# Thirteenth seven-product slot in the first half of the down projection, with its sums and difference schedule, and deferred splitting of the gate sums

A Trainium2 kernel in Tile, reviewed for correctness before it was run.

## The reference

~~~python
import jax, jax.numpy as jnp
from jax import lax
import numpy as np
D_MODEL = 2048
BATCH = 1
SEQ = 256
DEPTH = 1
RET_HEADS = 4
RET_HEAD_DIM = 256
RET_WIDTH = RET_HEADS * RET_HEAD_DIM
RET_CHUNK = 128
RET_ROPE_THETA = 10000.0
MOBA_HEADS = 8
MOBA_HEAD_DIM = 128
MOBA_WIDTH = MOBA_HEADS * MOBA_HEAD_DIM
MOBA_BLOCK = 256
MOBA_TOPK = 3
MOBA_Q_CHUNK = 64
ROPE_THETA = 500000.0
ROT_DIM = MOBA_HEAD_DIM // 4
D_FF = 5632
CONV_WIDTH = 3
EPS = 1e-6
IN_SIZES = (RET_WIDTH, RET_WIDTH, RET_WIDTH, RET_WIDTH,
            MOBA_WIDTH, MOBA_WIDTH, MOBA_WIDTH,
            D_MODEL, D_MODEL)
IN_TOTAL = sum(IN_SIZES)
kernel_name = "hybrid_retention_moba_convffn"
def rmsnorm(x, w):
    xf = x.astype(jnp.float32)
    y = xf * lax.rsqrt(jnp.mean(xf * xf, axis=-1, keepdims=True) + EPS)
    return (y * w.astype(jnp.float32)).astype(x.dtype)
def rotary(x, rot_dim, theta):
    S = x.shape[1]
    pos = jnp.arange(S, dtype=jnp.float32)
    inv_freq = jnp.asarray(theta, jnp.float32) ** (-jnp.arange(0, rot_dim, 2, dtype=jnp.float32) / rot_dim)
    ang = pos[:, None] * inv_freq[None, :]
    cos = jnp.cos(ang)[None, :, None, :]
    sin = jnp.sin(ang)[None, :, None, :]
    xr = x[..., :rot_dim].astype(jnp.float32)
    x1, x2 = jnp.split(xr, 2, axis=-1)
    rot = jnp.concatenate([x1 * cos - x2 * sin, x2 * cos + x1 * sin], axis=-1).astype(x.dtype)
    return jnp.concatenate([rot, x[..., rot_dim:]], axis=-1)
def retention(q, k, v):
    B, S, H, dk = q.shape
    dv = v.shape[-1]
    C = RET_CHUNK
    N = S // C
    q = q.astype(jnp.float32)
    k = k.astype(jnp.float32) * (dk ** -0.5)
    v = v.astype(jnp.float32)
    log_g = jnp.log1p(-jnp.exp2(-5.0 - jnp.arange(H, dtype=jnp.float32)))
    i = jnp.arange(C, dtype=jnp.float32)
    diff = i[:, None] - i[None, :]
    causal = diff >= 0
    decay = jnp.where(causal[None], jnp.exp(log_g[:, None, None] * jnp.where(causal, diff, 0.0)[None]), 0.0)
    xi = jnp.exp(log_g[:, None] * (i[None, :] + 1.0))
    zeta = jnp.exp(log_g[:, None] * (C - 1.0 - i[None, :]))
    g_chunk = jnp.exp(log_g * C)
    def to_chunks(t):
        return t.reshape(B, N, C, H, t.shape[-1]).transpose(1, 0, 3, 2, 4)
    def step(state, xs):
        qc, kc, vc = xs
        scores = jnp.einsum('bhqd,bhkd->bhqk', qc, kc) * decay[None]
        inner = jnp.einsum('bhqk,bhkd->bhqd', scores, vc)
        cross = jnp.einsum('bhqd,bhde->bhqe', qc, state) * xi[None, :, :, None]
        new_state = state * g_chunk[None, :, None, None] + jnp.einsum(
            'bhkd,bhke->bhde', kc * zeta[None, :, :, None], vc)
        return new_state, inner + cross
    init = jnp.zeros((B, H, dk, dv), jnp.float32)
    _, out = lax.scan(step, init, (to_chunks(q), to_chunks(k), to_chunks(v)))
    return out.transpose(1, 0, 3, 2, 4).reshape(B, S, H, dv)
def moba_attention(q, k, v):
    B, S, H, d = q.shape
    dtype = q.dtype
    BS = MOBA_BLOCK
    Cq = MOBA_Q_CHUNK
    NB = -(-S // BS)
    S_pad = NB * BS
    NQ = S // Cq
    topk = min(MOBA_TOPK, NB)
    scale = d ** -0.5
    qh = q.transpose(0, 2, 1, 3)
    pad = ((0, 0), (0, 0), (0, S_pad - S), (0, 0))
    kb = jnp.pad(k.transpose(0, 2, 1, 3), pad).reshape(B, H, NB, BS, d)
    vb = jnp.pad(v.transpose(0, 2, 1, 3), pad).reshape(B, H, NB, BS, d)
    kmean = jnp.mean(kb.astype(jnp.float32), axis=3)
    q_all = qh.reshape(B, H, NQ, Cq, d).transpose(0, 2, 1, 3, 4).reshape(B * NQ, H, Cq, d)
    b_idx = jnp.repeat(jnp.arange(B, dtype=jnp.int32), NQ)
    n_idx = jnp.tile(jnp.arange(NQ, dtype=jnp.int32), B)
    hh = jnp.arange(H)[:, None, None]
    def step(args):
        qc, b, n = args
        kb_b, vb_b, km_b = kb[b], vb[b], kmean[b]
        q0 = n * Cq
        cb = q0 // BS
        qpos = q0 + jnp.arange(Cq)
        bscore = jnp.einsum('hqd,hnd->hqn', qc.astype(jnp.float32), km_b)
        past = jnp.arange(NB) < cb
        bscore = jnp.where(past[None, None, :], bscore, -jnp.inf)
        _, idx = lax.top_k(bscore, topk)
        valid = idx < cb
        k_sel = kb_b[hh, idx]
        v_sel = vb_b[hh, idx]
        s_sel = jnp.einsum('hqd,hqnkd->hqnk', qc, k_sel, preferred_element_type=jnp.float32) * scale
        s_sel = jnp.where(valid[..., None], s_sel, -jnp.inf).reshape(H, Cq, topk * BS)
        k_own = lax.dynamic_index_in_dim(kb_b, cb, axis=1, keepdims=False)
        v_own = lax.dynamic_index_in_dim(vb_b, cb, axis=1, keepdims=False)
        s_own = jnp.einsum('hqd,hkd->hqk', qc, k_own, preferred_element_type=jnp.float32) * scale
        kpos = cb * BS + jnp.arange(BS)
        s_own = jnp.where((kpos[None, :] <= qpos[:, None])[None], s_own, -jnp.inf)
        p = jax.nn.softmax(jnp.concatenate([s_sel, s_own], axis=-1), axis=-1).astype(dtype)
        p_sel = p[..., :topk * BS].reshape(H, Cq, topk, BS)
        p_own = p[..., topk * BS:]
        o = jnp.einsum('hqnk,hqnkd->hqd', p_sel, v_sel) + jnp.einsum('hqk,hkd->hqd', p_own, v_own)
        return o.astype(dtype)
    out = lax.map(step, (q_all, b_idx, n_idx))
    return out.reshape(B, NQ, H, Cq, d).transpose(0, 1, 3, 2, 4).reshape(B, S, H * d)
def causal_dwconv(u, w, b):
    S = u.shape[1]
    up = jnp.pad(u, ((0, 0), (CONV_WIDTH - 1, 0), (0, 0)))
    y = b
    for j in range(CONV_WIDTH):
        y = y + w[j] * up[:, j:j + S]
    return y
def setup_inputs(seed: int = 0) -> dict:
    key = jax.random.key(seed)
    ks = jax.random.split(key, 14)
    f32 = jnp.float32
    def normal(k, shape, scale):
        return jax.random.normal(k, shape, f32) * scale
    def gain(k, shape):
        return 1.0 + 0.05 * jax.random.normal(k, shape, f32)
    return {
        "x": jax.random.normal(ks[0], (BATCH, SEQ, D_MODEL), f32),
        "attn_norm_w": gain(ks[1], (DEPTH, D_MODEL)),
        "w_in": normal(ks[2], (DEPTH, D_MODEL, IN_TOTAL), D_MODEL ** -0.5),
        "ret_norm_w": gain(ks[3], (DEPTH, RET_WIDTH)),
        "w_ret_up": normal(ks[4], (DEPTH, RET_WIDTH, D_MODEL), RET_WIDTH ** -0.5),
        "w_moba_up": normal(ks[5], (DEPTH, MOBA_WIDTH, D_MODEL), MOBA_WIDTH ** -0.5),
        "w_out": normal(ks[6], (DEPTH, D_MODEL, D_MODEL), D_MODEL ** -0.5),
        "ffn_norm_w": gain(ks[7], (DEPTH, D_MODEL)),
        "w_ffn_up": normal(ks[8], (DEPTH, D_MODEL, 2 * D_FF), D_MODEL ** -0.5),
        "conv_w": normal(ks[9], (DEPTH, CONV_WIDTH, 2 * D_FF), CONV_WIDTH ** -0.5),
        "conv_b": normal(ks[10], (DEPTH, 2 * D_FF), 0.01),
        "w_ffn_down": normal(ks[11], (DEPTH, D_FF, D_MODEL), D_FF ** -0.5),
        "final_norm_w": gain(ks[12], (D_MODEL,)),
    }
def reference(x, attn_norm_w, w_in, ret_norm_w, w_ret_up, w_moba_up, w_out,
              ffn_norm_w, w_ffn_up, conv_w, conv_b, w_ffn_down, final_norm_w):
    B, S, _ = x.shape
    split_at = [int(s) for s in np.cumsum(IN_SIZES)[:-1]]
    for l in range(DEPTH):
        h = rmsnorm(x, attn_norm_w[l])
        proj = h @ w_in[l]
        rq, rk, rv, rg, mq, mk, mv, g_ret, g_moba = jnp.split(proj, split_at, axis=-1)
        rq = rotary(rq.reshape(B, S, RET_HEADS, RET_HEAD_DIM), RET_HEAD_DIM, RET_ROPE_THETA)
        rk = rotary(rk.reshape(B, S, RET_HEADS, RET_HEAD_DIM), RET_HEAD_DIM, RET_ROPE_THETA)
        rv = rv.reshape(B, S, RET_HEADS, RET_HEAD_DIM)
        o_ret = retention(rq, rk, rv)
        o_ret = o_ret * lax.rsqrt(jnp.mean(o_ret * o_ret, axis=-1, keepdims=True) + EPS)
        o_ret = o_ret.reshape(B, S, RET_WIDTH).astype(x.dtype) * ret_norm_w[l]
        o_ret = jax.nn.silu(rg) * o_ret
        mq = rotary(mq.reshape(B, S, MOBA_HEADS, MOBA_HEAD_DIM), ROT_DIM, ROPE_THETA)
        mk = rotary(mk.reshape(B, S, MOBA_HEADS, MOBA_HEAD_DIM), ROT_DIM, ROPE_THETA)
        mv = mv.reshape(B, S, MOBA_HEADS, MOBA_HEAD_DIM)
        o_moba = moba_attention(mq, mk, mv)
        merged = jax.nn.sigmoid(g_ret) * (o_ret @ w_ret_up[l]) + jax.nn.sigmoid(g_moba) * (o_moba @ w_moba_up[l])
        x = x + merged @ w_out[l]
        h2 = rmsnorm(x, ffn_norm_w[l])
        up = causal_dwconv(h2 @ w_ffn_up[l], conv_w[l], conv_b[l])
        a, b = jnp.split(up, 2, axis=-1)
        x = x + (jax.nn.silu(a) * b) @ w_ffn_down[l]
    return rmsnorm(x, final_norm_w)
_drawn_inputs = setup_inputs
def setup_inputs(seed=0):
    import zlib
    import numpy as np
    out = dict(_drawn_inputs(seed))
    spreads = {}
    factors = {'ret_norm_w': 3.491, 'conv_b': 8.0}
    for name, (base, spread) in spreads.items():
        noise = np.random.default_rng([zlib.crc32(name.encode()), seed]).standard_normal(out[name].shape)
        drawn = base * np.exp(spread * noise) if base else spread * noise
        out[name] = __import__('jax').numpy.asarray(drawn.astype(out[name].dtype))
    for name, factor in factors.items():
        out[name] = (out[name] * factor).astype(out[name].dtype)
    return out
~~~

## The kernel before

This version passed the check below.

Parts that the change does not touch are left out, as marked.

~~~python
import functools
from contextlib import ExitStack
import numpy as np
import concourse.bass as bass
import concourse.tile as tile
from concourse import mybir
from concourse._compat import with_exitstack
F32 = mybir.dt.float32
F32R = mybir.dt.float32r
AF = mybir.ActivationFunctionType
OP = mybir.AluOpType
AX = mybir.AxisListType
PSUM = bass.MemoryType.PSUM
P = 128
S = 256
NT = S // P
D = 2048
KD = D // P
RH, RD = 4, 256
MH, MD = 8, 128
DFF = 5632
NFB = DFF // P
CW = 512
EPS = 1e-6
MASKED = -1e30
V_ATTN, V_RET, V_FFN, V_CONV = 0, 16, 24, 40
NVEC = V_CONV + 4 * 2 * NFB
RAW_BUFS, PART_BUFS = 5, 4
def pieces_in():
# ... lines 30 to 32 left out
    mk, mv = mq + mw, mq + 2 * mw
    gr = mq + 3 * mw
    gm = gr + D
    out = []
    for hg in range(2):
        for hp in range(2):
            h = 4 * hg + 2 * hp
            out.append(("mqk", h, [(b + MD * x, MD) for x in (h, h + 1) for b in (mk, mq)]))
            if hp == 0:
                out.append(("mv", hg, [(mv + CW * hg, CW)]))
    for hg in range(2):
        vg = [("rv", hg, [(rv + CW * hg, CW)]), ("rg", hg, [(rg + CW * hg, CW)])]
        qk = [("rqk", h, [(rk + RD * h, RD), (rq + RD * h, RD)]) for h in (2 * hg, 2 * hg + 1)]
        out += qk + vg if hg else vg + qk
    gates = [(("gr", c, [(gr + CW * c, CW)]), ("gm", c, [(gm + CW * c, CW)])) for c in range(D // CW)]
    return out, gates
def plan():
    first, gates = pieces_in()
    groups = [(k, n, "w_in", cols, D) for k, n, cols in first]
    for c in range(D // CW):
        for k, n, cols in gates[c]:
            groups.append((k, n, "w_in", cols, D))
        groups.append(("um", c, "w_moba_up", [(CW * c, CW)], MH * MD))
        groups.append(("ur", c, "w_ret_up", [(CW * c, CW)], RH * RD))
    for c in range(D // CW):
        groups.append(("wo", c, "w_out", [(CW * c, CW)], D))
    for f in range(0, NFB, 2):
        cols = [(b + P * x, P) for x in (f, f + 1) for b in (0, DFF)]
        groups.append(("up", f, "w_ffn_up", cols, D))
    for c in range(D // CW):
        groups.append(("dn", c, "w_ffn_down", [(CW * c, CW)], DFF))
    return groups
SEVEN = ((4, 5, 7, 8, 9, 11, 12, 13, 15, 16, 17, 19), (1, 2, 3, 4, 6, 7, 8, 10, 11, 12, 14, 15, 16))
SEVEN_K = ((0, 1, 2, 3, 4, 5, 6, 7, 8, 9, 10, 11), (4, 5, 8, 9, 11, 7, 10, 0, 1, 2, 3, 6, 12))
IN_PLACE = (4, 7, 11, 15, 19, 23, 32, 36)
SUMS_IN_UP = (6, 10, 12, 14, 18, 20, 22, 24, 28, 32, 36, 38, 40)
SUMS_FROM = {1: (1, "xb2"), 2: (2, "xb1"), 3: (3, "xb1"), 5: (4, "q1"), 6: (5, "q1"), 7: (6, "ua"), 8: (7, "wa"),
             10: (8, "xb1"), 11: (9, "xb1"), 12: (10, "xb2"), 14: (11, "ua"), 27: (0, "q1"), 28: (1, "q1"),
             30: (2, "ua"), 31: (3, "wa"), 33: (6, "xb2"), 35: (12, "ua")}
RELOADS, WEIGHTS_AT = (13, 16, 34, 36), 15
PAD = 8
SEVEN_GATES, SEVEN_OUT = ((4, 5, 6),) + ((0, 1, 3, 4, 6),) * 2 + ((0, 1, 2, 4, 5, 6),), ((3, 5), (1, 2, 4))
GATES_AT, SUMS_AT_ONCE = 56, (4, 12, 15, 18, 24, 27, 30, 36, 40, 51, 53, 57, 60)
SUMS_IN_GATES = (0, 9, 33)
PREPARED_AT = (5, 19, 23, 27, 31, 33, 35, 38, 42, 46, 51)
def paired(first, where, n):
    rest = list(range(len(where), n))
    out = []
    for i in range(n):
        k = where.index(i) if i in where else rest.pop(0)
        out.append((i in where, [(g, k) for g in first]))
    return out
def middle():
    out = []
    for c in range(D // CW):
        out += paired([("gr", c), ("gm", c)], SEVEN_GATES[c], KD // 2)
        for g in (("um", c), ("ur", c)):
            out += [(False, [(g, k), (g, k + 1)]) for k in (0, 2)]
    for p in range(2):
        out += paired([("wo", 2 * p), ("wo", 2 * p + 1)], SEVEN_OUT[p], KD // 2)
    return out
def down():
    out = []
    for p, where in enumerate(SEVEN):
        c = 2 * p
        rest = list(range(len(where), NFB // 4 * 2))
        for i in range(NFB // 2):
            if p == 1 and i == NFB // 2 - 4:
                for d in (c, c + 1):
                    out += [(False, [(rest[j], d), (rest[j + 1], d)]) for j in (0, 2)]
                break
            k = SEVEN_K[p][where.index(i)] if i in where else rest.pop(0)
            out.append((i in where, [(k, c), (k, c + 1)]))
    return out
@with_exitstack
def block(ctx: ExitStack, tc: tile.TileContext, a):
    nc = tc.nc
    groups = plan()
    sb = ctx.enter_context(tc.tile_pool(name="sb", bufs=1))
    rp = ctx.enter_context(tc.tile_pool(name="rp", bufs=1, side="right"))
    wp = ctx.enter_context(tc.tile_pool(name="wp", bufs=1))
    wq = ctx.enter_context(tc.tile_pool(name="wq", bufs=1))
    ps = ctx.enter_context(tc.tile_pool(name="ps", bufs=1, space=PSUM))
    banks = ExitStack()
    spare = {"att": banks.enter_context(tc.tile_pool(name="psa", bufs=1, space=PSUM))}
    px = ctx.enter_context(tc.tile_pool(name="px", bufs=1))
    left, right = ExitStack(), ExitStack()
    dr = ctx.enter_context(tc.tile_pool(name="dr", bufs=1, space=bass.MemoryType.DRAM))
    above = ExitStack()
    ctx.enter_context(tc.manual_schedule())
    def pool(stack, name, side="left"):
        return stack.enter_context(tc.tile_pool(name=name, bufs=1, side=side))
# ... lines 125 to 133 left out
    for kind, n, _, _, rows in groups:
        if kind == "gr" and n == 0:
            order += [at_half[g] + k for _, two in middle() for g, k in two]
        if kind == "up" or len(order) < at_half["gr", 0]:
            order += range(at_half[kind, n], at_half[kind, n] + rows // 256)
    order += [at_half["dn", c] + k for _, two in down() for k, c in two]
    down_at = n_halves // 2 - NFB
    ready = [GATES_AT + i for i, (seven, two) in enumerate(middle())
             if seven and i not in SUMS_AT_ONCE]
    assert len(ready) == len(PREPARED_AT)
    ready += [down_at + i for i, (seven, _) in enumerate(down()) if seven and i not in IN_PLACE]
    ready = {2 * i: j for j, i in enumerate(ready)}
    differences = dr.tile([len(ready), P, 4 * CW], F32, name="differences")
    sums_kept = dr.tile([len(SUMS_IN_UP), P, 2 * CW], F32, name="sums_kept")
# ... lines 148 to 167 left out
    def load(n, *some):
        if n < n_halves:
            if n not in raws:
                raws[n] = rp.tile([P, 2 * CW], F32, name="raw", bufs=RAW_BUFS)
# ... lines 172 to 178 left out
    def get_gate(j):
        if j < len(PREPARED_AT):
            if j == 0:
                got.extend(two_of(rt.tile([P, 2, 3, CW], F32, name="got", tag="p", bufs=1)))
# ... lines 183 to 192 left out
    def part(n, *some):
        if n < n_halves:
            if n not in parts:
                parts[n] = [wp.tile([P, 2 * CW], F32R, name=x, bufs=PART_BUFS) for x in ("whi", "wlo")]
            for w in some or spans(n):
                split2(parts[n][0][:, w], parts[n][1][:, w], raws[n][:, w])
            if not some or some[0] == spans(n)[-1]:
                raws.pop(n)
                load(n + RAW_BUFS)
    def split2(hi, lo, full, scale=None):
        if scale is None:
            nc.scalar.activation(hi, full, AF.Copy)
            nc.vector.tensor_sub(lo, full, f32(hi))
        else:
            nc.scalar.activation(hi, full, AF.Copy, scale=scale)
            nc.vector.scalar_tensor_tensor(lo, full, scale, f32(hi), op0=OP.mult, op1=OP.subtract)
    stream, between = [], []
    def mm(out, a, b, to=between, **kw):
        to.append(lambda: nc.tensor.matmul(out, a, b, **kw))
    def mm3(out, ah, al, bh, bl, start, stop, **kw):
        mm(out, ah, bh, start=start, stop=False, **kw)
        mm(out, ah, bl, start=False, stop=False, **kw)
        mm(out, al, bh, start=False, stop=stop, **kw)
    def all3(products):
        for bank, edges, ah, al, bh, bl in products:
# ... lines 218 to 223 left out
    def flip(out, full):
        between.append(lambda: nc.tensor.transpose(out, full, ident))
    def issue():
        middle = len(stream) // 2
# ... lines 228 to 231 left out
    def att(name):
        return spare["att"].tile([P, 512], F32, name=name, tag="att", bufs=4)
    def first_pair():
        return ps.tile([P, 2, 512], F32, name="acc", bufs=2)
    def second_pair():
        if "up" not in spare:
            banks.close()
            spare.pop("att")
            spare["up"] = banks.enter_context(tc.tile_pool(name="psu", bufs=1, space=PSUM))
        return spare["up"].tile([P, 2, 512], F32, name="acc2", bufs=2)
# ... lines 242 to 245 left out
    def rsqrt(name, ss, n):
        nt = ss.shape[1]
        ms = sb.tile([P, nt], F32, name=name + "ms", bufs=2)
        nc.vector.tensor_scalar(ms, ss, 1.0 / n, EPS, op0=OP.mult, op1=OP.add)
        r = sb.tile([P, nt], F32, name=name, bufs=2)
        nc.gpsimd.tensor_tensor(r, ms, mhalf[:, :nt], op=OP.pow)
        return r
    def across(r):
        t = att("across")
        for j in range(NT):
            mm(t[:, j * P:(j + 1) * P], r[:, j:j + 1].to_broadcast([P, P]), ident, start=True, stop=True)
        return t[:, :S]
    tasks = []
    def spawn(task, *args, after=0):
        def stages():
            for _ in range(after):
                yield
            rest = task(*args)
            if rest is not None:
                yield from rest
        tasks.append(stages())
    def run_tasks():
        for g in list(tasks):
# ... lines 269 to 272 left out
    sb.tile([P, PAD], F32, name="pad")
    vec = sb.tile([P, NVEC], F32, name="vec")
    ident = sb.tile([P, P], F32, name="ident")
    early = sb.tile([P, 1], F32, name="early")
    nc.gpsimd.memset(early, 1.0)
    mhalf = sb.tile([P, NT], F32, name="mhalf")
    nc.gpsimd.memset(mhalf, -0.5)
    xtiles = []
    for i, n in enumerate((4, 4, 2, 6)):
        x = px.tile([P, n, 2, S], F32R, name=f"xb{i}", bufs=1)
# ... lines 283 to 285 left out
    ot = {k: px.tile([P, 8, S], F32R, name="ot" + k) for k in ("rh", "rl", "mh", "ml")}
# ... lines 287 to 293 left out
    def load_x(k, n=4):
        if k % 8 == 0:
            x = big["xt"][k // 8] = wq.tile([P, 2, D // 2], F32, name="xt", tag=f"q{k // 8}", bufs=1)
# ... lines 297 to 304 left out
    def setup():
        cst = {}
        def fetch(*names):
            for name in names:
                p = a[name].shape[0]
                cst[name] = p0.tile([p, a[name].shape[1]], F32, name=name)
# ... lines 311 to 313 left out
        sums = p0.tile([P, NT, 2], F32, name="sums")
        rows = []
        def fetch_rows():
            i = len(rows)
            rows.append(big["xt"][i // 2][:, i % 2, :])
            nc.sync.dma_start(rows[i], xrows[:, i // 2, (i % 2) * D // 2:(i % 2 + 1) * D // 2])
        def square(i):
            nc.scalar.activation(rows[i], rows[i], AF.Square, accum_out=sums[:, i // 2, i % 2:i % 2 + 1])
        fetch_rows()
        yield
# ... lines 324 to 334 left out
        k1["mask"] = p1.tile([P, P], F32, name="maskf")
        nc.scalar.activation(k1["mask"], cst["mask"], AF.Copy)
        square(2)
        square(3)
        ss = p0.tile([P, NT], F32, name="ss")
        nc.vector.reduce_sum(ss, sums, axis=AX.X)
        k1["r1"] = rsqrt("r1", ss, D)
        yield
        b = across(k1["r1"])
        yield
        for name, p in (("rcos", P), ("mcos", P), ("msin", 32)):
            k1[name] = p1.tile([p, S], F32, name=name + "r")
            nc.vector.tensor_mul(k1[name], cst[name], b[:p])
        k1["rsin"] = p1.tile([P, 2, S], F32, name="rsinr")
# ... lines 349 to 351 left out
        k1["decay"] = p1.tile([P, RH, S], F32, name="decay")
# ... lines 353 to 358 left out
    def summed(acc, name):
        full = p1.tile([P, 2, S], F32, name=name, tag="full", bufs=2)
# ... lines 361 to 363 left out
    def moba(full, h):
        sw = p1.tile([32, 2, S], F32, name="sw", tag="tmp", bufs=2)
# ... lines 366 to 370 left out
        both = p1.tile([P, 2, 2, S], F32R, name="mkq", tag="kq", bufs=4)
# ... lines 372 to 378 left out
        st = p1.tile([P, 3, 2], F32, name="st", bufs=2)
        pe = p1.tile([P, 384], F32, name="pe", bufs=2)
# ... lines 381 to 390 left out
        ri = p1.tile([P, 2], F32, name="ri", bufs=2)
# ... lines 392 to 400 left out
        th = p1.tile([P, 384], F32R, name="th", bufs=2)
        tl = p1.tile([P, 384], F32R, name="tl", bufs=2)
# ... lines 403 to 411 left out
    def retention(fulls, h):
        hv = slice((h % 2) * RD, (h % 2 + 1) * RD)
        hs, ls = [], []
        for full in fulls:
            b = p1.tile([P, 2, S], F32, name="rb", tag="tmp", bufs=2)
# ... lines 417 to 421 left out
        for full in fulls:
            both = p1.tile([P, 2, 2, S], F32R, name="rkq", tag="kq", bufs=4)
# ... lines 424 to 434 left out
        full = p1.tile([P, 384], F32, name="sd", tag="pe", bufs=2)
        nc.vector.tensor_mul(full[:, :S], s[:, :S], k1["decay"][:, h, :])
        rest = p1.tile([P, 2, P], F32, name="rest", bufs=1)
# ... lines 438 to 440 left out
        th = p1.tile([P, 384], F32R, name="rth", tag="th", bufs=2)
        tl = p1.tile([P, 384], F32R, name="rtl", tag="tl", bufs=2)
# ... lines 443 to 449 left out
        mm3(o[:, RD:], th[:, P:S], tl[:, P:S], *v[0], True, False)
        mm3(o[:, RD:], th[:, S:], tl[:, S:], *v[1], False, True)
        yield
        ss = p1.tile([P, NT], F32, name="rss", bufs=2)
        on = p1.tile([P, NT, RD], F32, name="on", **({"tag": "full", "bufs": 2} if h == 3 else {"bufs": 1}))
# ... lines 455 to 471 left out
        for k, full, w in ks:
            nc.scalar.activation(ot["rh"][:, k, :], full, AF.Copy, scale=w)
        for k, full, w in ks:
            nc.vector.scalar_tensor_tensor(ot["rl"][:, k, :], full, w, f32(ot["rh"][:, k, :]),
                                           op0=OP.mult, op1=OP.subtract)
    def renew_x():
        x = px.tile([P, 6, 2, S], F32R, name="xb3", bufs=1)
# ... lines 479 to 483 left out
    def flips(full, two, c, gates):
# ... lines 485 to 490 left out
        for b in range(2):
            k = 4 * c + 2 * b
            if gates:
                if len(big["mh"]) == c:
                    for x, tag in zip("hl", (("mgh2", "mgl2"), ("room", "g4"))[c - 2]):
                        big["m" + x].append(big["pm"].tile([P, 4, S], F32R, name=f"mg{x}{c}", tag=tag, bufs=1))
# ... lines 497 to 501 left out
    def x2_half(pool_x, tag):
        return pool_x.tile([P, NT, 2 * CW], F32, name="x2", tag=tag, bufs=1)
# ... lines 504 to 509 left out
    def second_norm():
        ss = sb.tile([P, NT], F32, name="ss2t")
# ... lines 512 to 516 left out
        big["r2b"] = sb.tile([P, S], F32, name="r2b")
# ... lines 518 to 524 left out
    def ffn(acc, f):
        u = big["u"][f % 2]
        y = big["y"][f % 2]
        nc.scalar.activation(y, acc[:, :, S:], AF.Copy)
        nc.vector.tensor_add(y, acc[:, :, :S], y)
        nc.vector.tensor_mul(u[:, :, 2:], y, twice(big["r2b"]))
# ... lines 531 to 544 left out
    def finish(acc, t, more):
        c, half = D // CW - 1, CW // 2
        x3, v3 = [x[:, t, :] for x in big["x2"]], slice(CW, 2 * CW)
        ms = sb.tile([P, 3], F32, name="r3ms", bufs=2)
        r = sb.tile([P, 1], F32, name="r3", bufs=2)
# ... lines 550 to 568 left out
        yield
        nc.scalar.activation(x3[0][:, :3 * half], x3[0][:, :3 * half], AF.Copy, scale=r)
        nc.scalar.dma_start(orows[:, t, :3 * half], x3[0][:, :3 * half])
        for h, b, e in ((0, 3, 4), (1, 0, 2), (1, 2, 3), (1, 3, 4)):
# ... lines 573 to 575 left out
            elif t == 0 and (h, b) == (1, 0):
                nc.scalar.activation(v, v, AF.Copy, scale=r)
            else:
                nc.vector.tensor_scalar_mul(v, v, r)
# ... lines 580 to 583 left out
    def opened(kind, n):
# ... lines 585 to 589 left out
        elif kind == "rg":
            now[kind, n] = p1.tile([P, NT, CW], F32, name="gate", bufs=1)
# ... lines 592 to 595 left out
    def gated(c):
        return [big[pg].tile([P, NT, CW], F32, name=name, bufs=1) for pg, name in (
            ("pg" if c % 2 == 0 else "pg2", f"sr{c % 2}"), ("pg", "sm"))]
    def middle_pool():
        assert not tasks, len(tasks)
        left.close()
        pm = big["pm"] = pool(left, "pm")
        big["pg2"] = pool(right, "pg2", "right")
        for x in "hl":
            big["m" + x] = [pm.tile([P, 4, S], F32R, name=f"mg{x}{c}") for c in range(2)]
        big["room"] = two_of(pm.tile([P, 2, CW], F32, name="room"))
        big["tt"] = two_of(pm.tile([P, 2, CW], F32, name="tt"))
        big["th"], big["tl"] = (pm.tile([P, 3, CW], F32R, name="t" + x) for x in "hl")
    def closed(kind, n, acc, more):
        if kind in ("mv", "rv"):
            if kind == "mv":
                both = p1.tile([P, NT, CW], F32, name="vfull", tag="gate", bufs=1)
                fulls = [both[:, t, :] for t in range(NT)]
            else:
                fulls = [p1.tile([P, CW], F32, name="vfull", tag="full", bufs=2) for _ in range(NT)]
            for t, full in enumerate(fulls):
                nc.scalar.activation(full, acc[:, t, :], AF.Copy)
            spawn(keep_v, fulls, *now[kind, n], after=0 if kind == "rv" else 1 if n else 3)
        elif kind == "rg":
# ... lines 620 to 626 left out
        elif kind == "up":
            if n == 0:
# ... lines 629 to 633 left out
                big["gh"], big["gl"] = (pf.tile([P, NFB - 16, S], F32R, name="g" + x) for x in "hl")
                big["s4"] = pf.tile([P, 2, 4, P], F32R, name="made", tag="wa", bufs=1)
                ua, ub = (pf.tile([P, n * S + 4], F32, name=x, bufs=1) for x, n in (("ua", 4), ("ub", 6)))
                y1, u1 = ua[:, :2 * S], ua[:, 2 * S:]
                u0, y0 = ub[:, :2 * S + 4], ub[:, 2 * S + 4:4 * S + 4]
                g = pf.tile([P, 2 * S], F32, name="g")
# ... lines 640 to 646 left out
    idle = p1.tile([P, 2, S], F32, name="idle", tag="tmp", bufs=2)
    nc.vector.memset(idle[:, 0, :], 0.0)
    t = att("idle")
    for _ in range(5):
        nc.tensor.matmul(t[:, :S], idle[:, 0, :P], idle[:, 0, :], start=True, stop=True)
    nc.scalar.dma_start(vec[:, :V_RET], a["vec"][:, :V_RET])
    nc.scalar.activation(early, early, AF.Copy)
    load_x(0, 2)
    load(0)
# ... lines 656 to 667 left out
    def wide_products(accs, k0, halves, nk, blocks):
        tiles = [(k0 + 2 * h + j, hl, b, slice(j * CW + b * P, j * CW + (b + 1) * P))
                 for h, hl in enumerate(halves) for j in range(2) for b in blocks]
        for kt, (hi, _), b, w in tiles:
            mm(accs[b], hi[:, w], xb[kt], start=kt == 0, stop=False, to=stream)
        for kt, (_, lo), b, w in tiles:
            mm(accs[b][:, :S], lo[:, w], xh[kt], start=False, stop=kt == nk - 1, to=stream)
    def split_three(th, tl, tt):
        if len(tt) == 3:
# ... lines 677 to 681 left out
    def seven_parts(n, tt, th, tl, first=None, whole=True):
        r, q = raws.pop(n), raws.pop(n + 1)
        b11, b21, b12, b22 = r[:, :CW], r[:, CW:], q[:, :CW], q[:, CW:]
        for i in range(2):
            parts[n + i] = [wp.tile([P, 2 * CW], F32R, name=x, bufs=PART_BUFS) for x in ("whi", "wlo")]
# ... lines 687 to 700 left out
    def three(tile):
        return [tile[:, x, :] for x in range(3)]
    def two_blocks(k, kind="dn"):
        f = 2 * k
        if kind in ("gr", "gm"):
            return [xtiles[k][:, :, x, :] for x in range(2)]
        if kind in ("um", "ur", "wo"):
            tiles = [big["m" + x][f // 4] if kind == "wo" else ot[kind[1] + x] for x in "hl"]
            if kind == "wo":
                f %= 4
            return [x[:, f:f + 2, :] for x in tiles]
        if f < 16:
            x = "rm"[f // 8]
            return ot[x + "h"][:, f % 8:f % 8 + 2, :], ot[x + "l"][:, f % 8:f % 8 + 2, :]
        return big["gh"][:, f - 16:f - 14, :], big["gl"][:, f - 16:f - 14, :]
    def sums_tile(pool_k, tag):
        return pool_k.tile([P, 2, 4, P], F32R, name="s", tag=tag, bufs=1)
    def gate_sums(k):
        if k % 2 == 0:
            big.setdefault("sums", []).append(wq.tile([P, 2, 2, 4, P], F32R, name="s", tag=f"q{1 - k // 2}", bufs=1))
        return big["sums"][k // 2][:, k % 2]
    def seven_sums(k, out, kind="dn"):
        ah, al = two_blocks(k, kind)
        room = big["room"]
        x = room[0].rearrange("p (k t) -> p k t", k=2)
        sums = room[1].rearrange("p (i t) -> p i t", i=4) if len(room) > 1 else f32(out[:, 1])
        nc.vector.tensor_add(x, f32(ah), f32(al))
        nc.vector.tensor_add(sums[:, 0, :], x[:, 0, P:], x[:, 1, P:])
        nc.vector.tensor_sub(sums[:, 2, :], x[:, 1, P:], x[:, 1, :P])
        nc.vector.tensor_sub(sums[:, 1, :], sums[:, 0, :], x[:, 1, :P])
        nc.vector.tensor_sub(sums[:, 3, :], x[:, 0, :P], sums[:, 1, :])
        big["s", kind, k] = out
        hi, lo = out[:, 0], out[:, 1]
        nc.scalar.activation(hi, sums, AF.Copy)
        nc.vector.tensor_sub(lo, sums, f32(hi))
    def get_sums(k, tag):
        if tag in ("xb1", "q1"):
            if k % 2 == 0:
                big[tag] = (px if tag == "xb1" else wq).tile([P, 2, 2, 4, P], F32R, name="s", tag=tag, bufs=1)
            s = big[tag][:, k % 2]
        else:
            s = sums_tile(px if tag == "xb2" else big["pf"], tag)
        big["s", "dn", k] = s
        nc.sync.dma_start(f32(s).rearrange("p a i t -> p (a i t)"), sums_kept[k])
    def get_differences(j):
        n = sevens[j] if j < len(sevens) else None
        if n in ready:
            nc.sync.dma_start(flat(big["got"][j % 2]), differences[ready[n], :, :3 * CW])
    def split_differences(j, th, tl):
        split2(th, tl, big["got"][j % 2])
        get_differences(j + 2)
    def seven_products(xs, sums, t124, accs, halves):
        def a(t, kk):
            return [x[:, kk, t * P:(t + 1) * P] for x in xs]
        def b(half, kk):
            return [x[:, kk * CW:(kk + 1) * CW] for x in halves[half]]
        ss = [[sums[:, x, i, :] for x in range(2)] for i in range(4)]
        t1, t2, t4 = t124
        all3([(accs.bank(key), functools.partial(accs.edges, key), *x, *y) for key, x, y in (
            ((0, 0), a(0, 0), b(0, 0)), ((0, 1), ss[3], b(1, 0)), ("e0", a(0, 1), b(0, 1)), ("e3", ss[2], b(1, 1)),
            ("e1", ss[0], t1), ("e2", ss[1], t2), ((1, 0), a(1, 0), t4))])
    def plain_products(two, xs_of, accs, halves):
        some = []
        for (k, j), (hi, lo) in zip(two, halves):
            xs = xs_of(k)
            for kk in range(2):
                w = slice(kk * CW, (kk + 1) * CW)
                some += [(accs.bank((t, j)), functools.partial(accs.edges, (t, j)),
                          *(x[:, kk, t * P:(t + 1) * P] for x in xs), hi[:, w], lo[:, w]) for t in range(NT)]
        all3(some)
    class Banks:
# ... lines 772 to 790 left out
    def gathered(banks_of, c, v):
        e = [banks_of.bank(f"e{i}") for i in range(4)]
        (x11, x12), (x21, x22) = [[x2_of(c + j)[:, t, :] for j in range(2)] for t in range(NT)]
        nc.scalar.activation(v, e[2], AF.Copy)
        nc.vector.tensor_add(x11, e[0], x11)
        nc.vector.tensor_add(v, e[0], v)
# ... lines 797 to 803 left out
    def gates_gathered(banks_of, sr, sm):
        e = [banks_of.bank(f"e{i}") for i in range(4)]
        nc.scalar.activation(sr[:, 0, :], e[0], AF.Copy)
        nc.vector.tensor_add(sm[:, 0, :], e[2], sr[:, 0, :])
        nc.vector.tensor_add(sr[:, 1, :], e[3], sm[:, 0, :])
# ... lines 809 to 822 left out
    def middle_slots(slot):
# ... lines 824 to 826 left out
        t124 = [two_of(p1.tile([P, 2, CW], F32R, name="t", tag="kq", bufs=4)) for _ in range(3)]
        th, tl = [list(x) for x in zip(*t124)]
        t124 = turned_round(t124)
        for i, (seven, two) in enumerate(slots):
# ... lines 831 to 845 left out
            elif not out and q in (8, 10):
                at = Banks([r if q == 8 else fa], [], [(False, (0, 0))] * 2)
            elif out and q % 8 == 0:
                at = Banks(*(([fc, r], fa + fb) if q else ([fa, fb], fc + r)),
                           [(sv, (0, 1)) for sv, _ in slots[i:i + 8]])
            if out and q == 3:
                right.close()
                po = pool(right, "po", "right")
                big["junk"] = po.tile([P, CW], F32, name="junk")
                v = po.tile([P, CW], F32, name="v")
                big["x2"] = [x2_half(wq, f"q{i}") for i in range(2)]
                for k in ("ss2", "ss3"):
                    big[k] = sb.tile([P, NT, 4 + (k == "ss3")], F32, name=k)
# ... lines 859 to 861 left out
            if out and q % 8 == SEVEN_OUT[q // 8][-1] + 2:
                for _ in gather:
                    pass
                if q > 8:
                    turned = [flips(x2_of(j), bank, j, False)
                              for j, bank in enumerate((fa, fb))]
                    for g in turned:
# ... lines 869 to 887 left out
                split_three(th, tl, tt)
            if i + 1 < len(slots) and slots[i + 1][0] and n not in ready:
                if out:
                    tt = got[len(PREPARED_AT) % 2]
                    tt = turned_round(three(tt)) + [tt]
                elif i < 8:
                    tt = [p1.tile([P, CW], F32, name="tt", tag=x, bufs=2) for x in ("tmp", "tmp", "full")]
                else:
                    tt = big["tt"] + [big["room"][0]]
                seven_parts(n, tt, th, tl, summed_out if out and q == 8 else None, i not in (11, 35))
            else:
                part(n)
                part(n + 1)
                if n in ready and not seven:
                    split_gate(n, th, tl)
            if i and q == 0:
                if not seven:
                    times(r, sr)
                nc.vector.tensor_add(sr, sr, sm)
                last_sr = sr
                if out:
                    spawn(flips, sr, fc, c - 1, True, after=1)
                else:
                    sr, sm = gated(c)
            if not out:
                if i == 46:
                    big["out"] = px.tile([P, 3, 2, 4, P], F32R, name="s", tag="xb3", bufs=1)
                if i in (46, 47):
                    seven_sums(i - 46, big["out"][:, i - 46], "wo")
                if q == 8:
                    gates_done(gates, sr, sm)
                    if c:
                        spawn(flips, last_sr, fc, c - 1, True)
                elif q == 10:
                    times(r, sm)
                if q == 7:
                    gates = at
            else:
                if q % 8 == SEVEN_OUT[q // 8][-1] + 1:
                    gather = gathered(at, q // 8 * 2, v)
                    next(gather)
            run_tasks()
            if i in SUMS_IN_GATES:
                k = SUMS_IN_GATES.index(i) + 3
                seven_sums(k, gate_sums(k) if k < 4 else sums_tile(big["pm"], ("g4", "mgl2")[k - 4]), "gr")
            elif i == 52:
                big["room"] = big["tt"]
                seven_sums(2, big["out"][:, 2], "wo")
            halves = [parts.pop(2 * slot + h) for h in range(2)]
            if seven:
                k = two[0][1]
                seven_products(two_blocks(k, kind), big["s", "wo" if out else "gr", k], t124, at, halves)
            else:
                js = (0, 0) if two[0][0] == two[1][0] else (0, 1)
                plain_products([(k, j) for (_, k), j in zip(two, js)], lambda k: two_blocks(k, kind), at, halves)
            issue()
            if n in ready and seven:
                split_gate(n, th, tl)
            slot += 1
            if not out and q == 11:
                r, fa, fb, fc = fa, fb, fc, r
        renew_x()
        for j, bank in ((2, fc), (3, r)):
            summed_up(bank, j)
            spawn(flips, x2_of(j), bank, j, False, after=j - 2)
        for j in (2, 3):
            spawn(squares, j)
        spawn(second_norm, after=1)
        return slot
    def added(acc, c, squares=True):
        x3 = x2_of(c)
        nc.vector.tensor_add(x3, acc, x3)
# ... lines 960 to 967 left out
    def down_slots(slot):
# ... lines 969 to 973 left out
        room = wq.tile([P, 4, CW], F32, name="got", tag="q0", bufs=1)
# ... lines 975 to 977 left out
        for i, (seven, where) in enumerate(slots):
# ... lines 979 to 1002 left out
            if i in RELOADS:
                h, t = divmod(RELOADS.index(i), 2)
                if h and not t:
                    big["x2"][1] = x2_half(px, "xb1")
                nc.sync.dma_start(big["x2"][h][:, t, :], orows[:, t, 2 * CW * h:2 * CW * (h + 1)])
            if q == SEVEN[p][-1] + 1:
                spawn(gathered, at, 2 * p, v)
            if p == 1 and q == WEIGHTS_AT:
                big["wf"] = wq.tile([P, NT, 2 * CW], F32, name="wf", tag="q1", bufs=1)
                big["wf"] = big["wf"].rearrange("p a b -> p (a b)")
                nc.sync.dma_start(big["wf"], a["wf"][None, :].to_broadcast([P, D]))
            if p == 1 and q == per - 4:
                spawn(added, tiles[1][1], 3, False)
            if p == 1 and q == 19:
                weighted(0, 2)
# ... lines 1018 to 1020 left out
            if i == 2:
                big["got"][1] = big["pf"].tile([P, 3, CW], F32, name="got", tag="ub", bufs=1)
                get_differences(1)
            if p == 1 and q == per - 1:
                weighted(2, 1)
            halves = [parts.pop(2 * slot + h) for h in range(2)]
            if seven:
                k = where[0][0]
                seven_products(two_blocks(k), big["s", "dn", k], t124, at, halves)
                issue()
            elif p == 1 and q >= per - 2:
                if q == per - 2:
                    held = list(zip(where, halves))
                else:
                    held += zip(where, halves)
                    ending = []
                    for t in range(NT):
                        acc = tiles[0][t][:, 0, :]
                        whole = len(held) - t
                        for h, ((k, d), (hi, lo)) in enumerate(held[:whole]):
                            for j in range(2):
                                x = [y[:, j, t * P:(t + 1) * P] for y in two_blocks(k)]
                                w = slice(j * CW, (j + 1) * CW)
                                mm3(acc, *x, hi[:, w], lo[:, w], h + j == 0, h == whole - 1 and j == 1, to=stream)
                        ends = [tiles[0][0][:, 1, :CW // 2], tiles[1][1][:, 0, :CW // 2]] if t else None
                        for (k, d), (hi, lo) in held[whole:]:
                            for b, out in enumerate(ends):
                                for j in range(2):
                                    x = [y[:, j, t * P:(t + 1) * P] for y in two_blocks(k)]
                                    w = slice(j * CW + b * CW // 2, j * CW + (b + 1) * CW // 2)
                                    mm3(out, *x, hi[:, w], lo[:, w], j == 0, j == 1, to=stream)
                        issue()
                        ending.append(finish(acc, t, ends))
                        next(ending[t])
                        if t == 0:
# ... lines 1056 to 1070 left out
    def products(kind, n, act, accs, kc, halves, tokens, nk):
        if len(accs) == 4:
# ... lines 1073 to 1080 left out
            return
        for h, (hi, lo) in enumerate(halves):
            for j in range(2):
                kt = 4 * kc + 2 * h + j
# ... lines 1085 to 1087 left out
                for t in tokens:
                    tok = slice(t * P, (t + 1) * P)
                    mm3(accs[t], xs[0][:, tok], xs[1][:, tok], hi[:, w], lo[:, w], begin, end, to=stream)
    sevens = [2 * (down_at + i) for i, (seven, _) in enumerate(down()) if seven]
    slot, makers = 0, []
# ... lines 1093 to 1095 left out
    for kind, n, _, _, rows in groups:
        if kind == "gr" and n == 0:
            slot = middle_slots(slot)
        if kind in ("gr", "gm", "um", "ur", "wo", "dn"):
            continue
        nk = rows // P
# ... lines 1102 to 1108 left out
        for kc in range(nk // 4):
# ... lines 1110 to 1112 left out
            if kind == "rg" and n == 1 and kc in (1, 2):
                if kc == 1:
                    big["room"] = [p1.tile([P, CW], F32, name="room", tag=x, bufs=2) for x in ("tmp", "full")]
                seven_sums(kc - 1, gate_sums(kc - 1), "gr")
            if kind == "up" and n == 2:
                h, t = divmod(kc, 2)
                nc.sync.dma_start(orows[:, t, 2 * CW * h:2 * CW * (h + 1)], big["x2"][h][:, t, :])
            if kind == "up" and n in SUMS_IN_UP and kc in (1, 3):
                k = SUMS_IN_UP.index(n)
                if kc == 3:
                    nc.sync.dma_start(sums_kept[k], f32(big["s4"]).rearrange("p a i t -> p (a i t)"))
                else:
                    seven_sums(k, big["s4"])
            run_tasks()
            if kind == "rg" and n == 1 and kc == 3:
                seven_sums(2, gate_sums(2), "gr")
            if slot in fetched_at:
                j = fetched_at[slot]
                if j % 3:
                    b = wq.tile([P, 4, CW], F32, name="b", tag=f"q{j % 3 - 1}", bufs=1)
                else:
                    b = rt.tile([P, 6, CW], F32, name="b", tag="p", bufs=1)[:, :4, :]
                makers.append(make_ready(j, b, (PREPARED_AT[j] - slot, 0, 0, 1)))
            if kind == "up":
                j, at = divmod(2 * n + kc - 8, 4)
                j += len(PREPARED_AT)
                if at == 0 and j >= len(PREPARED_AT) and j in ready.values():
                    b = wq.tile([P, 4, CW], F32, name="b", tag=f"q{(j - len(PREPARED_AT)) % 2}", bufs=1)
                    makers.append(make_ready(j, b, (3, 1, 1, 2)))
            for one in list(makers):
                if next(one, makers) is makers:
                    makers.remove(one)
            if kind == "up" and n == NFB - 2 and kc == 3:
                get_sums(0, "wa")
            halves = [parts.pop(2 * slot + h) for h in range(2)]
            products(kind, n, act, accs, kc, halves, range(NT), nk)
            issue()
# ... lines 1150 to 1152 left out
    big["t"] = px.tile([P, 6, CW], F32R, name="t", tag="xb3", bufs=1)
# ... lines 1154 to 1158 left out
def stream(inputs):
    out = []
    for _, _, name, cols, rows in plan():
        w = inputs[name].reshape(rows, -1)
        w = np.concatenate([w[:, c:c + n] for c, n in cols], axis=1)
        out.append(w.reshape(rows // 256, 2, P, CW).transpose(0, 2, 1, 3).reshape(-1, P, 2 * CW))
    return np.concatenate(out, axis=0)
def constants():
# ... lines 1167 to 1184 left out
def kernel(**inputs):
# ... lines 1186 to 1201 left out
    }
    nc = bacc.Bacc("TRN2", target_bir_lowering=False, num_devices=1)
    arrays, aps = {}, {}
    for name, v in ins.items():
        v = np.ascontiguousarray(v)
        arrays[f"in_{name}"] = v
        aps[name] = nc.dram_tensor(f"in_{name}", v.shape, mybir.dt.from_np(v.dtype), kind="ExternalInput").ap()
    aps["out"] = nc.dram_tensor("out_0", (S, D), F32, kind="ExternalOutput").ap()
# ... lines 1210 to 1214 left out
~~~

## The change

The down projection replaces eight block products by seven in chosen slots. The change raises the first pair of output columns from 12 to 13 such slots, so both pairs now use blocks 0 to 12. The slot positions, the in-place set and the fetch table for stored sums are moved to match. Separately, the last two operations of `seven_sums` for the gates (the rounding copy and the remainder) can be put off to the next slot's `close_sums()`, so that the split of the next weights goes first on the scalar and vector engines.

~~~diff
--- before.py
+++ after.py
@@ -61,14 +61,14 @@
         groups.append(("up", f, "w_ffn_up", cols, D))
     for c in range(D // CW):
         groups.append(("dn", c, "w_ffn_down", [(CW * c, CW)], DFF))
     return groups
-SEVEN = ((4, 5, 7, 8, 9, 11, 12, 13, 15, 16, 17, 19), (1, 2, 3, 4, 6, 7, 8, 10, 11, 12, 14, 15, 16))
-SEVEN_K = ((0, 1, 2, 3, 4, 5, 6, 7, 8, 9, 10, 11), (4, 5, 8, 9, 11, 7, 10, 0, 1, 2, 3, 6, 12))
-IN_PLACE = (4, 7, 11, 15, 19, 23, 32, 36)
+SEVEN = ((3, 4, 6, 7, 8, 10, 11, 12, 14, 15, 16, 18, 19), (1, 2, 3, 4, 6, 7, 8, 10, 11, 12, 14, 15, 16))
+SEVEN_K = ((0, 1, 2, 3, 4, 5, 6, 7, 8, 9, 10, 11, 12), (4, 5, 8, 9, 11, 7, 10, 0, 1, 2, 3, 6, 12))
+IN_PLACE = (3, 6, 10, 14, 18, 23, 32, 36)
 SUMS_IN_UP = (6, 10, 12, 14, 18, 20, 22, 24, 28, 32, 36, 38, 40)
 SUMS_FROM = {1: (1, "xb2"), 2: (2, "xb1"), 3: (3, "xb1"), 5: (4, "q1"), 6: (5, "q1"), 7: (6, "ua"), 8: (7, "wa"),
-             10: (8, "xb1"), 11: (9, "xb1"), 12: (10, "xb2"), 14: (11, "ua"), 27: (0, "q1"), 28: (1, "q1"),
+             10: (8, "xb1"), 11: (9, "xb1"), 12: (10, "xb2"), 13: (11, "ua"), 15: (12, "wa"), 27: (0, "q1"), 28: (1, "q1"),
              30: (2, "ua"), 31: (3, "wa"), 33: (6, "xb2"), 35: (12, "ua")}
 RELOADS, WEIGHTS_AT = (13, 16, 34, 36), 15
 PAD = 8
 SEVEN_GATES, SEVEN_OUT = ((4, 5, 6),) + ((0, 1, 3, 4, 6),) * 2 + ((0, 1, 2, 4, 5, 6),), ((3, 5), (1, 2, 4))
@@ -718,9 +718,9 @@
     def gate_sums(k):
         if k % 2 == 0:
             big.setdefault("sums", []).append(wq.tile([P, 2, 2, 4, P], F32R, name="s", tag=f"q{1 - k // 2}", bufs=1))
         return big["sums"][k // 2][:, k % 2]
-    def seven_sums(k, out, kind="dn"):
+    def seven_sums(k, out, kind="dn", later=False):
         ah, al = two_blocks(k, kind)
         room = big["room"]
         x = room[0].rearrange("p (k t) -> p k t", k=2)
         sums = room[1].rearrange("p (i t) -> p i t", i=4) if len(room) > 1 else f32(out[:, 1])
@@ -729,11 +729,20 @@
         nc.vector.tensor_sub(sums[:, 2, :], x[:, 1, P:], x[:, 1, :P])
         nc.vector.tensor_sub(sums[:, 1, :], sums[:, 0, :], x[:, 1, :P])
         nc.vector.tensor_sub(sums[:, 3, :], x[:, 0, :P], sums[:, 1, :])
         big["s", kind, k] = out
-        hi, lo = out[:, 0], out[:, 1]
-        nc.scalar.activation(hi, sums, AF.Copy)
-        nc.vector.tensor_sub(lo, sums, f32(hi))
+        def rest():
+            hi, lo = out[:, 0], out[:, 1]
+            nc.scalar.activation(hi, sums, AF.Copy)
+            nc.vector.tensor_sub(lo, sums, f32(hi))
+        if later:
+            open_sums.append(rest)
+        else:
+            rest()
+    open_sums = []
+    def close_sums():
+        while open_sums:
+            open_sums.pop(0)()
     def get_sums(k, tag):
         if tag in ("xb1", "q1"):
             if k % 2 == 0:
                 big[tag] = (px if tag == "xb1" else wq).tile([P, 2, 2, 4, P], F32R, name="s", tag=tag, bufs=1)
@@ -899,8 +908,9 @@
                 part(n)
                 part(n + 1)
                 if n in ready and not seven:
                     split_gate(n, th, tl)
+            close_sums()
             if i and q == 0:
                 if not seven:
                     times(r, sr)
                 nc.vector.tensor_add(sr, sr, sm)
@@ -928,9 +938,9 @@
                     next(gather)
             run_tasks()
             if i in SUMS_IN_GATES:
                 k = SUMS_IN_GATES.index(i) + 3
-                seven_sums(k, gate_sums(k) if k < 4 else sums_tile(big["pm"], ("g4", "mgl2")[k - 4]), "gr")
+                seven_sums(k, gate_sums(k) if k < 4 else sums_tile(big["pm"], ("g4", "mgl2")[k - 4]), "gr", True)
             elif i == 52:
                 big["room"] = big["tt"]
                 seven_sums(2, big["out"][:, 2], "wo")
             halves = [parts.pop(2 * slot + h) for h in range(2)]
@@ -1124,9 +1134,9 @@
                 else:
                     seven_sums(k, big["s4"])
             run_tasks()
             if kind == "rg" and n == 1 and kc == 3:
-                seven_sums(2, gate_sums(2), "gr")
+                seven_sums(2, gate_sums(2), "gr", True)
             if slot in fetched_at:
                 j = fetched_at[slot]
                 if j % 3:
                     b = wq.tile([P, 4, CW], F32, name="b", tag=f"q{j % 3 - 1}", bufs=1)
~~~

## The check

The check is the build for the chip, then a run in the instruction-level simulator with its race detector on. The run must end, and the outputs must be finite and agree with the reference within bounds. The ways it can end:

A. it passes
B. a data race: two accesses to the same memory (SBUF, PSUM or DRAM) that nothing orders, a PSUM bank conflict among them
C. a semaphore race: a wait that different increments can meet, or an increment or clear that is not ordered with a wait and can change what the wait sees
D. deadlock or hang: instructions wait on each other for ever, whether the build finds the cycle, the simulator stops, or the run times out
E. NaN or inf turns up in an output or on the way
F. wrong values: finite, but they differ from the reference by more than the check allows
G. a read of memory that was never written or still holds another tile's data, or an access out of bounds
H. the build refuses the kernel: no space, an operand or instruction that the hardware rules do not allow, or a check of the builder such as low-precision accumulation
I. the chip stops the program with an error

## The review, before the run

**Slot arithmetic of `down()`.** The first pair has 22 slots and 13 sevens (3,4,6,7,8,10,11,12,14,15,16,18,19). That leaves 9 plain slots for `range(13, 22)`, so the counts match. The second pair is unchanged, and both cover k = 0..21 once.

**Differences.** The first pair has 8 prepared slots (4,7,8,11,12,15,16,19) against 7 before, so `ready` grows from 28 to 29. The last maker, j = 28, starts at `2 * n + kc` = 76 and needs about seven of the remaining twelve up slots. The parity of `got[j % 2]` shifts by one in the second pair. The visible code indexes it generically, though the in-place branch is left out. The DRAM tile takes its size from `len(ready)`. Safe as far as shown.

**Deferred sums.** `rest` captures `sums` and `out`, so rebinding `big["room"]` does no harm.
- k=2 is opened in the last `rg` slot and closed at middle slot 0; its first use is slot 6.
- k=3 is opened at 0, closed at 1 and used from slot 16.
- k=4 is opened at 9, closed at 10 and used at 18.
- k=5 is opened at 33, closed at 34 and used at 42.

No seven-slot split that borrows `room[0]` falls between an opening and its closing: the nearest are at i=11 and 35. `run_tasks()` also runs after `close_sums()` at slot 0.

**Stored sums in the down phase.** This place deserves the least trust. Each tag (`wa`, `ua`, `xb2`, `xb1`, `q1`) has one buffer. `big["s", "dn", k]` keeps whichever tile was fetched last for k. The table must serve both pairs, because several tiles loaded in the first pair are read again in the second. The second pair's uses, from `SEVEN[1]` and `SEVEN_K[1]`, are: 4 at 23, 5 at 24, 8 at 25, 9 at 26, 11 at 28, **7 at 29**, 10 at 30, 0 at 32, 1 at 33, 2 at 34, 3 at 36, 6 at 37, 12 at 38.

Tag by tag in the new version:
- `q1`: 4 and 5 are loaded at 5 and 6 and read at 8, 10, 23, 24. It is replaced at 27. Safe.
- `xb1`: 8 and 9 are loaded at 10 and 11 and last read at 26. The reload of `x2` comes at 34. Safe.
- `xb2`: 10 is loaded at 12 and read at 16 and 30. It is replaced at 33. Safe.
- `ua`: 11 is loaded at 13 and read at 18 and 28. It is replaced at 30. Safe.
- `wa`: 7 is loaded at 8 and read at 12 and again at 29. The new entry `15: (12, "wa")` asks for the same single buffer at slot 15, for use at slot 19.

Nothing fetches 7 again: the later entries are 0, 1, 2, 3, 6 and 12. Before the change, `wa` went from 7 straight to `31: (3, "wa")`, after slot 29, so 7 could stay resident.

At slot 29 `seven_products(two_blocks(k), big["s", "dn", k], ...)` therefore still names the old tile. That read is an accessor of the tile, so its release comes after slot 29's matmuls. The DMA for 12 cannot get the slot until that release. Slot 19's matmuls need that DMA, and slot 29's matmuls follow slot 19's on the tensor engine under `tc.manual_schedule()`.

The cycle is: load of 12 → release of 7 → matmuls of slot 29 → matmuls of slot 19 → load of 12. One buffer cannot satisfy it, and slot allocation at build should report it. If the old handle were instead released early, the result would be a read of another tile's bytes or wrong values.

The lines that consume `SUMS_FROM` are left out, but the old table fits this reading at every use.

**Space, PSUM, numerics.** No new SBUF tag or larger tile appears. PSUM banks and product order within a slot are unchanged, and one more seven-product slot alters rounding only slightly.

Chances: A 6%, B 2%, C 1%, D 77%, E 1%, F 4%, G 6%, H 3%, I 0%.

Forecast: D.

## The result

The version deadlocked.

~~~text
DeadlockException: Deadlock detected!
Tile s_11392 (needed by I-11393, InstDMACopy from kernel.py::753) is waiting for a slot of tag 'wa' of pool 'pf' (bufs=1); all of that tag's slots are held by s_11121.
If the tiles on a line above must be live at the same time, raise bufs= for their tag or give some of them another tag.
  line 1220, in kernel: with tile.TileContext(nc) as tc:
~~~

## The repair

A later version passed the same check. Against the failing version:

~~~diff
--- before.py
+++ after.py
@@ -57,24 +57,24 @@
     for c in range(D // CW):
         groups.append(("wo", c, "w_out", [(CW * c, CW)], D))
     for f in range(0, NFB, 2):
         cols = [(b + P * x, P) for x in (f, f + 1) for b in (0, DFF)]
         groups.append(("up", f, "w_ffn_up", cols, D))
     for c in range(D // CW):
         groups.append(("dn", c, "w_ffn_down", [(CW * c, CW)], DFF))
     return groups
 SEVEN = ((3, 4, 6, 7, 8, 10, 11, 12, 14, 15, 16, 18, 19), (1, 2, 3, 4, 6, 7, 8, 10, 11, 12, 14, 15, 16))
-SEVEN_K = ((0, 1, 2, 3, 4, 5, 6, 7, 8, 9, 10, 11, 12), (4, 5, 8, 9, 11, 7, 10, 0, 1, 2, 3, 6, 12))
+SEVEN_K = ((0, 1, 2, 3, 4, 5, 6, 7, 8, 9, 10, 11, 12), (4, 5, 8, 9, 11, 12, 10, 0, 1, 2, 3, 6, 7))
 IN_PLACE = (3, 6, 10, 14, 18, 23, 32, 36)
 SUMS_IN_UP = (6, 10, 12, 14, 18, 20, 22, 24, 28, 32, 36, 38, 40)
 SUMS_FROM = {1: (1, "xb2"), 2: (2, "xb1"), 3: (3, "xb1"), 5: (4, "q1"), 6: (5, "q1"), 7: (6, "ua"), 8: (7, "wa"),
              10: (8, "xb1"), 11: (9, "xb1"), 12: (10, "xb2"), 13: (11, "ua"), 15: (12, "wa"), 27: (0, "q1"), 28: (1, "q1"),
-             30: (2, "ua"), 31: (3, "wa"), 33: (6, "xb2"), 35: (12, "ua")}
+             30: (2, "ua"), 31: (3, "wa"), 33: (6, "xb2"), 35: (7, "ua")}
 RELOADS, WEIGHTS_AT = (13, 16, 34, 36), 15
 PAD = 8
 SEVEN_GATES, SEVEN_OUT = ((4, 5, 6),) + ((0, 1, 3, 4, 6),) * 2 + ((0, 1, 2, 4, 5, 6),), ((3, 5), (1, 2, 4))
 GATES_AT, SUMS_AT_ONCE = 56, (4, 12, 15, 18, 24, 27, 30, 36, 40, 51, 53, 57, 60)
 SUMS_IN_GATES = (0, 9, 33)
 PREPARED_AT = (5, 19, 23, 27, 31, 33, 35, 38, 42, 46, 51)
 def paired(first, where, n):
     rest = list(range(len(where), n))
     out = []
~~~

## Which parts matter

Each of these was run through the same check:

- only the part of the repair at lines 66 to 66 (from `SEVEN_K = ((0, 1, 2, 3, 4, 5, 6, 7, 8, 9, 10, 11, 12), (4, 5, 8, 9, 11`) of the failing version: deadlocked, as before
- only the part of the repair at lines 71 to 71 (from `30: (2, "ua"), 31: (3, "wa"), 33: (6, "xb2"), 35: (12, "ua")}`) of the failing version: deadlocked, as before

## Why

**The fault.** `get_sums` takes a tile from a tag with one buffer and records it under its block number: `big["s", "dn", k] = s`. A later slot reads whatever tile that key names. The change added `15: (12, "wa")` to `SUMS_FROM`, while `SEVEN_K[1]` still had block 7 in its sixth place. Block 7's sums had been fetched by `8: (7, "wa")`, and no entry fetches them again.

**The slots.** Key numbers are taken as down-slot numbers. The lines that consume the table are left out, but this reading fits every entry.

- Slot 8: block 7 is loaded into `wa`.
- Slot 12: block 7 is used. It is eighth in `SEVEN_K[0]`, and the eighth position in `SEVEN[0]` is 12.
- Slot 15: block 12 asks for `wa`.
- Slot 19: block 12 is used. It is the thirteenth.
- Slot 29: block 7 is used again. It is sixth in `SEVEN_K[1]`, at position 7, and 22 + 7 = 29.

**Holder and waiter.** In code order the holder comes first: block 7's tile, written at slot 8. The waiter follows: block 12's tile, first written at slot 15. The holder's last reader, at slot 29, stands after both. The load of 12 waits for the release of 7, and that release waits for slot 29's matmuls.

Slot 29 cannot run ahead of slot 19. The weight tiles are `wp.tile([P, 2 * CW], F32R, name=x, bufs=PART_BUFS)` with four buffers and two per name used in each slot. With the tensor engine in written order under `tc.manual_schedule()`, the parts of slot 29 need the buffers of slot 27, and so on through 25, 23 and 21 to 19. Slot 19's matmuls need the load of 12, which closes the cycle.

**The message.** It names tag `wa`, pool `pf`, `bufs=1` and a DMA at line 753. Counted from the hunk header, line 753 is the `dma_start` of `get_sums`. Four such loads use `wa`: 0, 7, 12 and 3. Block 0's tile is last read at slot 3, before block 7's load. The `wa` tile of 12 is last read at slot 19, before 3 is loaded at slot 31. Only the step from 7 to 12 overlaps.

Before the change `wa` went from 7 directly to `31: (3, "wa")`, after slot 29, so 7 could stay.

**The repair.** It exchanges 7 and 12 in `SEVEN_K[1]` and makes the last fetch `35: (7, "ua")`. The lifetimes in `wa` become 7 over slots 8 to 12, 12 over slots 15 to 29, and 3 over slots 31 to 36. Block 7 is loaded again from `sums_kept` for slot 38. In `ua`, block 2 is last read at slot 34, before the fetch at 35. This is a cure: no two tiles of the tag need to be live together, and each block is still used once in each pair.

**Both lines are needed, as the runs show.**

- `SEVEN_K` alone deadlocked. Block 7 is then read at slot 38 from the load at slot 8, since the entry at 35 still fetches 12.
- The `SUMS_FROM` line alone deadlocked. Block 7 is still read at slot 29, before the new fetch. Block 12 at slot 38 would also hold `wa` past the load of 3 at slot 31.

The deferred `rest()` and `close_sums()`, the new `SEVEN[0]`, `IN_PLACE` and `15: (12, "wa")` all stay in the version that passed. The entry at 15 is harmless once the tile of 7 loaded at slot 8 is no longer read after it.

**Not settled.** The tool prints neither the block numbers of its tiles nor the cycle, so the match rests on the count above. Fetching 7 again before slot 29, or a second `wa` buffer, was not run, and the space for the latter is not shown.

## On a chip

The build stops on the cycle, so this version yields no program to run on a chip. The conflict itself is real: if the load of 12 kept its wait it could never start, and if the wait were dropped it would overwrite the sums of 7 that slot 29 still reads. This rests on the code; the Trainium skill, "Debugging Trainium Hangs", lists an unsatisfiable set of dependencies among the usual causes of a hang.

## The review in hindsight

The review was right in letter and cause. The deciding step was to list, for each one-buffer tag, the loads whose tiles are read in both pairs, with their later uses. That gave "read at 12 and again at 29" for 7 beside the new load at slot 15, and "Nothing fetches 7 again". It also checked why the old table worked.

One link was thinner than it had to be. "slot 29's matmuls follow slot 19's on the tensor engine under `tc.manual_schedule()`" leans on what that call's name suggests.

The list for `wa` also left out the first load, `get_sums(0, "wa")`. It does no harm, since block 0's `wa` tile is last read at slot 3, but it had to be excluded before the message's tiles could be matched to 7 and 12.

## What to carry to other kernels

When a hand-written table assigns loads to tags with one buffer, write out for each tag every load and the last use of what it loaded, across all passes that reuse the data. An entry added for one pass can fall inside a lifetime that another pass still needs, although neither pass is wrong alone. When the order of use and the fetch table both encode that plan, change them together: here either half of the repair alone still deadlocked.
